# A change to a kernel

A Trainium2 kernel in raw Bass. Each change is traced through the code before it is run; then its result is given, and at the end why.

## The inputs

From the reference program:

~~~python
D_MODEL = 1024
BATCH = 1
SEQ = 512
DEPTH = 2
CHUNK = 64
HEAD_DIM = 64
NORM_EPS = 1e-6
D_FF = 2816
A_HEADS = 4
A_LEFT_CHUNKS = 8
A_REL_PAST = 128
A_REL_SIZE = CHUNK + A_REL_PAST
B_HEADS = 4
B_CONV = 4
C_Q_HEADS = 8
C_KV_HEADS = 2
C_WINDOW = 128
C_WINDOW_CHUNKS = C_WINDOW // CHUNK
ROPE_THETA = 10000.0
N_BRANCH = 3
N_ADA = 9
A_W = A_HEADS * HEAD_DIM
B_W = B_HEADS * HEAD_DIM
C_QW = C_Q_HEADS * HEAD_DIM
C_KVW = C_KV_HEADS * HEAD_DIM
IN_SIZES = (A_W, A_W, A_W, 3 * B_W, B_W, B_HEADS, B_HEADS, C_QW, C_KVW, C_KVW, N_BRANCH * D_MODEL)
IN_TOTAL = 3 * A_W + 4 * B_W + 2 * B_HEADS + C_QW + 2 * C_KVW + N_BRANCH * D_MODEL
F32 = jnp.float32
kernel_name = 'hybrid_chunk_causal_encoder_block'
_drawn_inputs = setup_inputs
def setup_inputs(seed: int = 0) -> dict:
    key = jax.random.key(seed)
    ks = jax.random.split(key, 24)
    def nrm(k, shape, scale):
        return jax.random.normal(k, shape, jnp.float32) * scale
    def gain(k, shape):
        return 1.0 + 0.05 * jax.random.normal(k, shape, jnp.float32)
    dt = jnp.exp(jax.random.uniform(ks[12], (DEPTH, B_HEADS), jnp.float32, math.log(1e-3), math.log(1e-1)))
    return {
        'x': nrm(ks[0], (BATCH, SEQ, D_MODEL), 1.0),
        'c': nrm(ks[1], (BATCH, D_MODEL), 1.0),
        'ada_w': nrm(ks[2], (DEPTH, D_MODEL, N_ADA * D_MODEL), 0.5 * D_MODEL ** -0.5),
        'ada_b': nrm(ks[3], (DEPTH, N_ADA * D_MODEL), 0.1),
        'ffn1_norm_g': gain(ks[4], (DEPTH, D_MODEL)),
        'ffn1_w_in': nrm(ks[5], (DEPTH, D_MODEL, 2 * D_FF), D_MODEL ** -0.5),
        'ffn1_w_out': nrm(ks[6], (DEPTH, D_FF, D_MODEL), D_FF ** -0.5),
        'mix_norm_g': gain(ks[7], (DEPTH, D_MODEL)),
        'mix_w_in': nrm(ks[8], (DEPTH, D_MODEL, IN_TOTAL), D_MODEL ** -0.5),
        'a_rel_bias': nrm(ks[9], (DEPTH, A_HEADS, A_REL_SIZE), 0.5),
        'b_conv_w': nrm(ks[10], (DEPTH, B_CONV, 3 * B_W), B_CONV ** -0.5),
        'b_a_log': jnp.log(jax.random.uniform(ks[11], (DEPTH, B_HEADS), jnp.float32, 1.0, 16.0)),
        'b_dt_bias': dt + jnp.log(-jnp.expm1(-dt)),
        'b_norm_g': gain(ks[13], (DEPTH, HEAD_DIM)),
        'c_sinks': nrm(ks[14], (DEPTH, C_Q_HEADS), 1.0),
        'w_up_a': nrm(ks[15], (DEPTH, A_W, D_MODEL), A_W ** -0.5),
        'w_up_b': nrm(ks[16], (DEPTH, B_W, D_MODEL), B_W ** -0.5),
        'w_up_c': nrm(ks[17], (DEPTH, C_QW, D_MODEL), C_QW ** -0.5),
        'mix_w_out': nrm(ks[18], (DEPTH, D_MODEL, D_MODEL), D_MODEL ** -0.5),
        'ffn2_norm_g': gain(ks[19], (DEPTH, D_MODEL)),
        'ffn2_w_in': nrm(ks[20], (DEPTH, D_MODEL, 2 * D_FF), D_MODEL ** -0.5),
        'ffn2_w_out': nrm(ks[21], (DEPTH, D_FF, D_MODEL), D_FF ** -0.5),
        'final_norm_g': gain(ks[22], (D_MODEL,)),
    }
def setup_inputs(seed=0):
    import zlib
    import numpy as np
    out = dict(_drawn_inputs(seed))
    spreads = {}
    factors = {'ffn1_norm_g': 5.019,
     'mix_norm_g': 3.318,
     'a_rel_bias': 3.478,
     'b_norm_g': 6.765,
     'c_sinks': 46.651,
     'ffn2_norm_g': 5.062}
    for name, (base, spread) in spreads.items():
        noise = np.random.default_rng([zlib.crc32(name.encode()), seed]).standard_normal(out[name].shape)
        drawn = base * np.exp(spread * noise) if base else spread * noise
        out[name] = jnp.asarray(drawn.astype(out[name].dtype))
    for name, factor in factors.items():
        out[name] = (out[name] * factor).astype(out[name].dtype)
    return out
~~~

## The kernel

This version passes the check below. Parts that the changes do not touch are left out, as marked.

~~~python
from contextlib import ExitStack
import numpy as np
import concourse.bass as bass
from concourse import mybir
F32 = mybir.dt.float32
F32R = mybir.dt.float32r
ALU = mybir.AluOpType
ACT = mybir.ActivationFunctionType
AX = mybir.AxisListType
P = 128
D_MODEL, SEQ, DEPTH = 1024, 512, 2
CHUNK, HEAD = 64, 64
D_FF = 2816
EPS = 1e-6
KD = D_MODEL // P
TT = SEQ // P
NCH = SEQ // CHUNK
F_HALF = (12, 10)
KMAX = max(F_HALF)
ADA_FIRST, ADA_LAYER, ADA_MAIN = 16, 72, 56
ADA_LOTS = KD
RAW = 4
UNITS = 180
# ... lines 24 to 40 left out
HALF = CHUNK // 2
# ... lines 42 to 46 left out
    def __init__(self, sem, per_layer, credit=0):
        self.sem, self.per_layer, self.credit = sem, per_layer, credit
    def at(self, layer, n):
        return layer * self.per_layer + (n + self.credit)
def encoder_kernel(nc, a, out):
    ctx = ExitStack()
    with ctx:
        base = [16512]
        def place(name, shape, dt, at=None):
# ... lines 56 to 69 left out
        wh = place("wh", [P, 2, KMAX * P], F32R)
        wl = place("wl", [P, 2, KMAX * P], F32R)
# ... lines 72 to 78 left out
        final_g = place("final_g", [P, KD], F32)
# ... lines 80 to 82 left out
        gate_eff = place("gate_eff", [P, KD], F32)
        ident = place("ident", [P, P], F32)
        ones_mean = place("ones_mean", [P, P], F32)
        eps = place("eps", [P, 3], F32)
# ... lines 87 to 107 left out
        root_tok = place("root_tok", [P, TT], F32)
        rstd_tok = place("rstd_tok", [P, TT], F32)
# ... lines 110 to 113 left out
        ssq = place("ssq", [P, SEQ], F32)
        sq = place("sq", [P, 2, SEQ], F32)
# ... lines 116 to 118 left out
        hh = place("hh", [P, KMAX, SEQ], F32R, A0)
        hl = place("hl", [P, KMAX, SEQ], F32R, A0 + KMAX * 2048)
# ... lines 121 to 154 left out
        PS = ctx.enter_context(nc.psum_tensor("PS", [P, 8, SEQ], F32))
# ... lines 156 to 159 left out
        def sig(name, per_layer=0, credit=0):
            return Signal(ctx.enter_context(nc.semaphore(name)), per_layer, credit)
        arrived = [sig(f"arrived{j}", 16 * UNITS // RAW) for j in range(RAW)]
        hi_ready = sig("hi_ready", UNITS, RAW)
        lo_ready = sig("lo_ready", UNITS, RAW)
        unit_done = sig("unit_done", UNITS, 2)
# ... lines 166 to 192 left out
        norm_mm = sig("norm_mm", 3)
        rstd_mm = sig("rstd_mm", 3)
        root_done = sig("root_done", 3)
        rstd_done = sig("rstd_done", 3)
# ... lines 197 to 202 left out
        hl_done = sig("hl_done", 44)
        x_done = sig("x_done", 40, 2)
        sq_done = sig("sq_done", 24)
        ssq_done = sig("ssq_done", 18)
# ... lines 207 to 277 left out
        o_lo = sig("o_lo", 8)
        sig_done = sig("sig_done", 8)
        merge_step = sig("merge_step", 16)
        up_part = sig("up_part", 16)
        mg_part = sig("mg_part", 8)
# ... lines 283 to 288 stand in the diff
        def half_columns(m, lv, which):
            return m[:, :, :].rearrange("p s (b two w) -> p (s b) two w", two=2, w=2 ** lv)[:, :, which, :]
        def half_bank(bank, lv):
            return PS[:, bank, 0:8 * HALF].rearrange("p (b w) -> p b w", w=2 ** lv)
        def norm_index(l, s):
# ... lines 294 to 299 stand in the diff
        def _(e):
            e.dma_start(ones_mean[:, :], a["ones_mean"]).then_inc(mean_in.sem, 16)
            e.dma_start(cond_k[:, :], a["c_k"]).then_inc(cond_k_in.sem, 16)
            for j in range(KD // 2):
                e.dma_start(x[:, 2 * j:2 * j + 2, :], a["x"][:, 2 * j:2 * j + 2, :]).then_inc(x_in[j].sem, 16)
            e.dma_start(ident_q[:, :], a["ident_q"]).then_inc(consts_in.sem, 16)
            for t, src in ((eps, "eps"), (ident, "ident"), (ada_b, "ada_b"), (final_g, "final_g")):
# ... lines 307 to 310 left out
            def load(l, m, j, src, K, norms=0):
                if norms and j < 2:
                    e.wait_ge(shift_mm.sem, norms)
                n = l * UNITS + (4 * m + j + 1)
                e.wait_ge(hi_ready.sem, n)
                e.wait_ge(lo_ready.sem, n)
                e.dma_start(raw[:, j, 0:K * P], src).then_inc(arrived[j].sem, 16)
            for l in range(DEPTH):
                def ffn(first, name):
                    m0 = first // RAW
                    for half, F in enumerate(F_HALF):
                        start = l == 0 and first == 0 and half == 0
                        if start:
                            for j in range(4):
                                if j < 2:
                                    ada_lot(j)
                                elif j == 2:
# ... lines 328 to 336 left out
                        norms = 0 if half or start else norm_index(l, first // SUB) + 1
                        with e.Fori(1 - half, F // 2) as i:
                            for j in range(4):
                                load(l, m0 + i, j, a[name + "_in"][l * 44 + F_HALF[0] * 2 * half + 4 * i + j], KD, norms)
                        m0 += F // 2
                        with e.Fori(0, 2) as i:
                            for j in range(4):
                                load(l, m0 + i, j, a[f"{name}_out{half}"][l * 8 + 4 * i + j], F)
                        m0 += 2
                ffn(0, "ffn1")
                e.wait_ge(x_done.sem, x_done.at(l, 0))
# ... lines 348 to 352 left out
                for j in range(4):
                    load(l, MIX // RAW, j, a["mix_in"][l * 44 + j], KD)
                with e.Fori(1, 11) as i:
                    for j in range(4):
                        load(l, MIX // RAW + i, j, a["mix_in"][l * 44 + 4 * i + j], KD, norm_index(l, 1) + 1)
                with e.Fori(0, 2) as i:
                    for j in range(4):
                        load(l, U_UP // RAW + i, j, a["mix_up"][l * 8 + 4 * i + j], KD)
                with e.Fori(0, 2) as i:
# ... lines 362 to 370 stand in the diff
        def _(e):
            e.wait_ge(arrived[3].sem, 16)
            for t, src in ((tri, "tri"), (same_chunk, "same_chunk"), (tri_c, "tri_c"), (later_c, "later_c"), (ident_c, "ident_c"),
                           (cos, "cos"),
                           (sin, "sin"), (c_mask, "c_mask"), (a_mask, "a_mask")):
# ... lines 376 to 380 left out
            def load_rotated(l, i):
# ... lines 382 to 386 left out
                for p0 in range(0, P, 32):
                    p1 = p0 + 32 if p0 % 64 == 0 else p0 - 32
                    e.dma_start(sq[p0:p0 + 32, i % 2, :], ct[i][p1:p1 + 32, :]).then_inc(rot_in[i % 2].sem, 16)
            def spread_rows(l):
                e.wait_ge(rows_done.sem, rows_done.at(l, 2))
                for c in range(2):
                    for dst, r in ((g_rows, slice(0, 4)), (b_rows, slice(32, 36))):
# ... lines 394 to 398 left out
                for c in range(2):
                    half = slice(64 * c, 64 * c + 64)
                    for dst, src, there in ((gb[half, :], g_rows[c:c + 1].rearrange("c t s j -> c (t s j)"), gb_in),
                                            (bb[half, :], b_rows[c:c + 1].rearrange("c t s j -> c (t s j)"), bb_in)):
                        e.dma_start(dst, src.broadcast_to([64, 16 * CHUNK])).then_inc(there.sem, 16)
# ... lines 404 to 420 left out
        def _(e):
            def unit(l, n, j, K, bank, xh, xl, waits=None, ks=None, used=False):
                ks = range(K) if ks is None else ks
                if ks[0] == 0:
                    e.wait_ge(lo_ready.sem, n + (1 + RAW))
                for k in ks:
                    if waits is not None:
                        waits(k)
                    for w, v in ((wh, xh), (wh, xl), (wl, xh)):
                        mm = e.matmul(PS[:, bank, :], w[:, j % 2, k * P:(k + 1) * P], v[:, k, :],
                                      start=(k == 0 and w is wh and v is xh), stop=(k == K - 1 and w is wl))
                    if used and k < K - 1:
                        mm.then_inc(row_used.sem, 1)
                if ks[-1] == K - 1:
                    mm.then_inc(unit_done.sem, 1)
# ... lines 436 to 444 left out
            def first_pair(l, n, banks, s):
                for step in range(KD + LAG):
                    if (l, s) == (0, 0) and 1 <= step < KD - 1:
                        first_sums(step + 1)
                    for j, k, terms in ((0, step, 0), (1, step - LAG, None), (0, step, 1)):
                        if not 0 <= k < KD:
                            continue
                        if k == 0:
                            e.wait_ge(lo_ready.sem, n + (j + 1 + RAW))
# ... lines 454 to 462 left out
                        if k == KD - 1 and terms != 0:
                            mm.then_inc(unit_done.sem, 1)
            def spread():
# ... lines 466 to 468 left out
                mm.then_inc(rstd_mm.sem, 1)
            def token_sums(v, first, last):
                for t in range(TT):
                    for g in range(4):
                        mm = e.matmul(PS[32 * g:32 * g + 32, 6, t:t + 1], v[:, t * P + 32 * g:t * P + 32 * g + 32],
                                      ones_mean[:, 0:1], start=first and t == 0, stop=last and t == TT - 1,
                                      skip_group_check=True)
                return mm
            def first_units(l, n, banks, s):
# ... lines 478 to 485 left out
                mm.then_inc(norm_mm.sem, 1)
                unit(l, n, 0, KD, banks[0], yh, yl, row_there, range(3, 5))
                e.wait_ge(rstd_done.sem, rstd_done.at(l, s + 1))
# ... lines 489 to 507 left out
            def norm(l, s):
                e.wait_ge(ssq_done.sem, ssq_done.at(l, 6 * (s + 1)))
                token_sums(ssq[:, :], True, False)
                e.wait_ge(sq_done.sem, sq_done.at(l, 8 * (s + 1)))
                mm = token_sums(sq[:, 1, :], False, True)
                mm.then_inc(norm_mm.sem, 1)
                if (l, s) == (0, 0):
                    e.wait_ge(cond_done.sem, 1)
                    first_sums(0)
                e.wait_ge(rstd_done.sem, rstd_done.at(l, s + 1))
                spread()
                if (l, s) == (0, 0):
                    first_sums(1)
            def ffn(l, s, first):
                base_f = 22 * (s // 2)
                n0 = first
                for half, F in enumerate(F_HALF):
                    def in_unit(i, j):
                        n = l * UNITS + 4 * i + (n0 + j)
                        f = l * 44 + 2 * i + (base_f + F_HALF[0] * half + j // 2)
                        e.wait_ge((h_done if j % 2 else silu_done).sem, f + 1)
                        unit(l, n, j, KD, (0, 2, 1, 3)[j], uh, ul)
                    if half == 0:
                        e.wait_ge(h_done.sem, h_done.at(l, base_f - 1))
                        if (l, s) == (0, 0):
                            first_pair(l, l * UNITS + n0, (0, 2), s)
                            in_unit(0, 2)
                        else:
                            first_units(l, l * UNITS + n0, (0, 2), s)
                            e.wait_ge(silu_done.sem, silu_done.at(l, base_f))
                            third_unit(l, l * UNITS + n0, s, 1)
                        in_unit(0, 3)
                    with e.Fori(1 - half, F // 2) as i:
                        for j in range(4):
# ... lines 542 to 556 stand in the diff
                    unit(l, l * UNITS + (MIX + m), m, KD, m % 4, uh, ul)
                at_quarter = [0]
                def gates(quarters):
                    for _ in range(quarters):
                        g, part = divmod(at_quarter[0], 4)
                        at_quarter[0] += 1
                        m = gate_unit(g)
                        if part == 0:
                            if g == 18:
                                e.wait_ge(exp_done.sem, exp_done.at(l, TT - 1))
                            elif g == 23:
# ... lines 568 to 570 left out
                        unit(l, l * UNITS + (MIX + m), m, KD, gate_bank(g), uh, ul,
                             ks=range(2 * part, 2 * part + 2))
                def proj_a(i, ks=range(KD)):
                    if ks[0] == 0:
                        e.wait_ge(in_done.sem, in_done.at(l, M_A + i))
                    unit(l, l * UNITS + (MIX + M_A + i), M_A + i, KD, 7, uh, ul, ks=ks)
                e.wait_ge(in_done.sem, l * 44 + 2)
                first_units(l, l * UNITS + MIX, (0, 1), 1)
                e.wait_ge(in_done.sem, in_done.at(l, -1))
                third_unit(l, l * UNITS + MIX, 1, 2)
# ... lines 581 to 691 left out
                def state_to_outputs(n):
                    for s in HALVES_IN_TURN:
# ... lines 694 to 696 left out
                        e.matmul(PS[r, 6 + n % 2, o0:o0 + CHUNK], st[r, n, pair, :],
                                 bp[r, pair, n * CHUNK:(n + 1) * CHUNK], start=n < 2 and pair == 0, stop=False,
                                 skip_group_check=True)
# ... lines 700 to 883 left out
                for d in range(KD):
                    n = l * UNITS + (U_UP + d)
                    e.wait_ge(mg_used.sem, l * 8 + (d + 1))
                    e.wait_ge(lo_ready.sem, n + (1 + RAW))
                    for b, ks in ((2, range(4, 8)), (1, range(2, 4)), (0, range(0, 2))):
# ... lines 889 to 891 left out
                        for k in ks:
                            for w, v in ((wh, oh), (wh, ol), (wl, oh)):
                                mm = e.matmul(PS[:, 3 * (d % 2) + b, :], w[:, d % 2, k * P:(k + 1) * P], v[:, k, :],
                                              start=(k == ks[0] and w is wh and v is oh),
                                              stop=(k == ks[-1] and w is wl))
                        mm.then_inc((up_part if b else unit_done).sem, 1)
                def m_there(k):
                    e.wait_ge(ml_done.sem, ml_done.at(l, k + 1))
                def out_unit(d):
                    e.wait_ge(x_done.sem, x_done.at(l, out_index(l, 1, 0, d) - 1))
                    n = l * UNITS + U_OUT + d
                    if d != 1:
                        unit(l, n, d, KD, 6 + d % 2, uh, ul, m_there if d == 0 else None)
                        return
                    e.wait_ge(hi_ready.sem, n + (1 + RAW))
                    for k in range(KD):
                        for v in (uh, ul):
                            e.matmul(PS[:, 7, :], wh[:, 1, k * P:(k + 1) * P], v[:, k, :], start=k == 0 and v is uh,
                                     stop=False)
                    e.wait_ge(lo_ready.sem, n + (1 + RAW))
                    for k in range(KD):
                        mm = e.matmul(PS[:, 7, :], wl[:, 1, k * P:(k + 1) * P], uh[:, k, :], start=False, stop=k == KD - 1)
                    mm.then_inc(unit_done.sem, 1)
                for d in range(KD):
                    out_unit(d)
            e.wait_ge(mean_in.sem, 16)
            for _ in range(WAKE):
                e.matmul(PS[:, 3, 0:P], ones_mean[:, :], ones_mean[:, :], start=True, stop=True)
            e.wait_ge(consts_in.sem, 16 * 6)
            norm(0, 0)
            for l in range(DEPTH):
# ... lines 923 to 929 stand in the diff
                for j in range(4):
                    if last and to_norm and j == 3:
                        pass
                    elif j < 2:
                        split(l, m0, i, j + 2, K)
                    elif not last:
                        split(l, m0 + 1, i, j - 2, K)
                    elif nxt is not None:
                        split(l, m0 + 1, i, j - 2, nxt)
                    use(i, j)
            peeled = 1 if deferred is not None or bodies == 2 else 0
            if deferred is not None:
# ... lines 942 to 948 left out
            elif peeled:
                body(0, False)
            if bodies > 2:
                with e.Fori(peeled, bodies - 1) as i:
# ... lines 953 to 955 left out
        def _(e):
            def split(l, m0, i, j, K):
                e.wait_ge(arrived[j].sem, l * (16 * UNITS // RAW) + 16 * i + 16 * (m0 + 1))
                e.wait_ge(unit_done.sem, l * UNITS + 4 * i + (4 * m0 + j + 1))
                e.activation(wh[:, j % 2, 0:K * P], raw[:, j, 0:K * P], ACT.Copy).then_inc(hi_ready.sem, 1)
            def multiplied(l, n, i=0):
                e.wait_ge(unit_done.sem, l * UNITS + 4 * i + (n + 3))
            def square(l, s, d):
                if d >= 3:
                    e.wait_ge(ssq_done.sem, ssq_done.at(l, 6 * (s + 1) + d - 2))
                e.activation(ssq[:, :] if d == 0 else sq[:, d % 2, :], x[:, d, :], ACT.Square).then_inc(sq_done.sem, 1)
            def scaled(l, s, d):
                if d == 0:
                    e.wait_ge(mods_done.sem, mods_done.at(l, s + 1))
                e.activation(scaled_rows(s)[0][:, d, :], x[:, d, :], ACT.Identity, scale=scale_eff[:, d:d + 1],
                             bias=eps[:, 2:3]).then_inc(yh_done.sem, 1)
            def root(l, s):
                e.wait_ge(norm_mm.sem, norm_mm.at(l, s + 1))
                e.activation(root_tok[:, :], PS[:, 6, 0:TT], ACT.Sqrt, bias=eps[:, 0:1]).then_inc(root_done.sem, 1)
            def norm(l, s, n):
                q = norm_index(l, s)
                split(l, n // 4, 0, 1, KD)
                root(l, s)
                e.wait_ge(rstd_mm.sem, rstd_mm.at(l, s + 1))
                e.activation(h32[:, 1, :], PS[:, 6, :], ACT.Copy).then_inc(rstd_kept.sem, 1)
                split(l, n // 4, 0, 2, KD)
                for k in range(KD):
                    if k < KD - 1:
                        e.wait_ge(row_used.sem, (KD - 1) * q + k + 1)
                    else:
                        multiplied(l, n + 1)
                    e.wait_ge(t_done.sem, t_done.at(l, 8 * s + k + 1))
                    e.activation(uh[:, k, :], t_buf[:, k % 4, :], ACT.Identity, bias=mod[:, k:k + 1])\
                        .then_inc(uh_done.sem, 1)
                split(l, n // 4, 0, 3, KD)
            def ffn(l, s, first, last):
                base_f = 22 * (s // 2)
                for half, F in enumerate(F_HALF):
                    f0 = base_f + F_HALF[0] * half
                    def use_in(i, j):
                        multiplied(l, first + j, i)
                        f = l * 44 + 2 * i + (f0 + j // 2)
                        if apart and isinstance(i, int) and (i, j) == (0, 0):
                            e.wait_ge(scaled_out.sem, 2 * norm_index(l, s) + 1)
                            e.wait_ge(shift_done.sem, 2 * norm_index(l, s) + 2)
                            e.activation(silu_s[:, 0, :], silu_s[:, 0, :], ACT.Silu, bias=shift_out[:, 0:1])\
                                .then_inc(silu_done.sem, 1)
                        elif j % 2 == 0:
                            e.wait_ge(h_done.sem, f + 1)
                            e.activation(silu_s[:, j // 2, :], PS[:, j // 2, :], ACT.Silu).then_inc(silu_done.sem, 1)
                        else:
                            e.wait_ge(h_done.sem, f + 3)
                            dst = hh[:, bass.ds(2 * i + j // 2, 1), :].rearrange("p a n -> p (a n)")
                            e.activation(dst, h32[:, j // 2, :], ACT.Copy).then_inc(hh_done.sem, 1)
                    apart = half == 0 and (l, s) != (0, 0)
# ... lines 1011 to 1017 stand in the diff
                            e.wait_ge(x_done.sem, x_done.at(l, out_index(l, s, half, d) + 1))
                            square(l, s, d)
                            if not last_norm:
                                scaled(*next_norm, d)
                    next_norm = (l, 1) if s == 0 else (l + 1, 0)
                    last_norm = next_norm[0] == DEPTH
# ... lines 1024 to 1029 stand in the diff
                    split(l, (n + 2) // 4, 0, (n + 2) % 4, KD)
                def project(m, dst, bank):
                    if m < 2:
                        e.wait_ge(scaled_out.sem, 2 * norm_index(l, 1) + m + 1)
                        e.wait_ge(shift_done.sem, 2 * norm_index(l, 1) + 2)
                        e.activation(dst, dst, ACT.Identity, bias=shift_out[:, m:m + 1]).then_inc(in_done.sem, 1)
                        return
                    ahead(MIX + m)
                    multiplied(l, MIX + m)
                    e.activation(dst, PS[:, bank, :], ACT.Silu if m in (6, 7) else ACT.Copy).then_inc(in_done.sem, 1)
                def projected_a(i):
                    multiplied(l, MIX + M_A + i)
# ... lines 1042 to 1045 left out
                def gate_step(g):
# ... lines 1047 to 1049 left out
                    multiplied(l, MIX + m)
                    if g >= 2:
                        e.wait_ge(gate_out[g % 2].sem, gate_out[g % 2].at(l, 16 * (g // 2)))
                    hold = (gate_hold, ssq)[g % 2]
# ... lines 1054 to 1058 left out
                def ab_nonlinear():
# ... lines 1060 to 1065 left out
                    e.activation(sc[:, 112:128], sc[:, 96:112], ACT.Ln, bias=eps[:, 1:2]).then_inc(ab_a.sem, 1)
# ... lines 1067 to 1075 left out
                for m in range(14):
# ... lines 1077 to 1083 left out
                    if 8 <= m <= 11:
# ... lines 1085 to 1088 left out
                        e.activation(sq[:, i % 2, :], bp[:, i, :], ACT.Square).then_inc(l2_sq.sem, 1)
# ... lines 1090 to 1135 left out
                for i in range(2):
                    e.activation(sq[:, i, :], bp[:, 4 + i, :], ACT.Square).then_inc(on_sq.sem, 1)
# ... lines 1138 to 1153 left out
                for t in range(TT):
# ... lines 1155 to 1158 left out
                    for h in range(8):
                        score = PS[:, 2 * (t % 2) + h // 4, (h % 4) * P:(h % 4 + 1) * P] if t else sco[:, h, cols]
                        e.activation(sco[:, h, cols], score, ACT.Exp, scale=HEAD ** -0.5 if t else 1.0,
                                     bias=mx[:, 16 + h:17 + h], accum_out=mx[:, 32 + h:33 + h])
# ... lines 1163 to 1232 left out
                for d in range(KD):
# ... lines 1234 to 1237 left out
                    e.wait_ge(x_done.sem, x_done.at(l, out_index(l, 1, 0, d) + 1))
                    square(l, 1, d)
                    scaled(l, 2, d)
            e.sem_inc(hi_ready.sem, RAW)
# ... lines 1242 to 1247 left out
            e.activation(warm[:, 0:1], eps[:, 0:1], ACT.Sqrt)
            root(0, 0)
            def first_row(k):
# ... lines 1251 to 1254 left out
                e.activation(uh[:, k, :], xn[k][:, :], ACT.Identity, scale=scale_eff[:, k:k + 1], bias=mod[:, k:k + 1])\
                    .then_inc(uh_done.sem, 1)
                e.activation(first_t[k % 4], xn[k][:, :], ACT.Identity, scale=scale_eff[:, k:k + 1],
                             bias=mod[:, k:k + 1]).then_inc(t_done.sem, 1)
# ... lines 1259 to 1268 left out
            for l in range(DEPTH):
                if l:
                    norm(l, 0, 0)
                ffn(l, 0, 0, False)
                norm(l, 1, SUB)
# ... lines 1274 to 1280 stand in the diff
            def split(l, m0, i, j, K):
                e.wait_ge(hi_ready.sem, l * UNITS + 4 * i + (4 * m0 + j + 1 + RAW))
                TTo(wl[:, j % 2, 0:K * P], raw[:, j, 0:K * P], wh[:, j % 2, 0:K * P], ALU.subtract)\
                    .then_inc(lo_ready.sem, 1)
            def multiplied(l, n, i=0):
                e.wait_ge(unit_done.sem, l * UNITS + 4 * i + (n + 3))
            def add_square(l, s, d, every=False):
                if d == 0 or (d == KD - 1 and not every):
                    return
                e.wait_ge(sq_done.sem, sq_done.at(l, 8 * (s + 1) + d + 1))
                if d >= 2:
                    e.wait_ge(ssq_done.sem, ssq_done.at(l, 6 * (s + 1) + d - 1))
                TTo(ssq[:, :], ssq[:, :], sq[:, d % 2, :], ALU.add)\
                    .then_inc((ssq_done if d < KD - 1 else ssq_all).sem, 1)
            def scaled_lo(l, s, d):
                e.wait_ge(yh_done.sem, 8 * norm_index(l, s) + d + 1)
                yh, yl = scaled_rows(s)
                STT(out=yl[:, d, :], in0=x[:, d, :], scalar=scale_eff[:, d:d + 1], in1=yh[:, d, :],
                    op0=ALU.mult, op1=ALU.subtract).then_inc(yl_done.sem, 1)
            def inverse_root(l, s):
                e.wait_ge(root_done.sem, root_done.at(l, s + 1))
                e.reciprocal(rstd_tok[:, :], root_tok[:, :]).then_inc(rstd_done.sem, 1)
            def shift_and_scale(l, s):
                e.wait_ge(ada_step.sem, ada_step.at(l, (0, 32, 56)[s]))
                q, v = bass.ds(l * 3 + s, 1), bass.ds(l * 72 + 24 * s, 16)
                TTo(mod[:, :], ada_sum[:, v], ada_b[:, v], ALU.add).then_inc(mod_done.sem, 1)
# ... lines 1307 to 1311 left out
            def norm(l, s, n):
                q = norm_index(l, s)
                scaled_lo(l, s, KD - 1)
                inverse_root(l, s)
                split(l, n // 4, 0, 1, KD)
                e.wait_ge(rstd_kept.sem, q + 1)
                def scaled(k):
                    if k >= 4:
                        e.wait_ge(ul_done.sem, ul_done.at(l, 8 * s + k - 3))
                    STT(out=t_buf[:, k % 4, :], in0=x[:, k, :], scalar=scale_eff[:, k:k + 1], in1=h32[:, 1, :],
                        op0=ALU.mult, op1=ALU.mult).then_inc(t_done.sem, 1)
                for k in range(4):
                    scaled(k)
                split(l, n // 4, 0, 2, KD)
                for k in range(KD):
                    e.wait_ge(uh_done.sem, uh_done.at(l, 8 * s + k + 1))
                    STT(out=ul[:, k, :], in0=t_buf[:, k % 4, :], scalar=mod[:, k:k + 1], in1=uh[:, k, :],
                        op0=ALU.add, op1=ALU.subtract).then_inc(ul_done.sem, 1)
                    if k + 4 < KD:
                        scaled(k + 4)
                split(l, n // 4, 0, 3, KD)
                e.wait_ge(shift_mm.sem, q + 1)
                for j in range(2):
                    c = slice(j * HALF, (j + 1) * HALF)
                    STT(out=pick[:, c], in0=PS[:, 7, c], scalar=1.0, in1=ident_q[:, :], op0=ALU.mult, op1=ALU.mult,
                        accum_out=shift_out[:, j:j + 1]).then_inc(shift_done.sem, 1)
            def times_root(l, n, banks, dsts):
                for j in range(2):
                    multiplied(l, n + j)
                    TTo(dsts[j], h32[:, 1, :], PS[:, banks[j], :], ALU.mult).then_inc(scaled_out.sem, 1)
            def ada_unit(l, pair, j, u):
                e.wait_ge(ada_in[j].sem, l * (16 * ADA_LAYER // 2) + 16 * pair + 16)
                STT(out=ada_raw[:, j, :], in0=ada_raw[:, j, :], scalar=1.0, in1=cond[:, :], op0=ALU.mult, op1=ALU.mult,
# ... lines 1345 to 1349 left out
            def gate_mods(l, s):
                e.wait_ge(ada_step.sem, ada_step.at(l, (8, 32, 56)[s]))
                v = bass.ds(l * 72 + (24 * s + 16), KD)
                TTo(gate_sum[:, :], ada_sum[:, v], ada_b[:, v], ALU.add).then_inc(gate_sum_done.sem, 1)
                e.wait_ge(gate_sum_done.sem, gate_sum_done.at(l, s + 1))
                TS(gate_eff[:, :], gate_sum[:, :], 1.0 if s == 1 else 0.5, None, ALU.mult)\
                    .then_inc(gate_mods_done.sem, 1)
                e.wait_ge(gate_mods_done.sem, gate_mods_done.at(l, s + 1))
# ... lines 1358 to 1363 stand in the diff
                    f0 = base_f + F_HALF[0] * half
                    def use_in(i, j):
                        if j % 2 == 0:
                            return
                        f = l * 44 + 2 * i + (f0 + j // 2)
                        multiplied(l, first + j, i)
                        e.wait_ge(silu_done.sem, f + 3)
                        if apart and isinstance(i, int) and (i, j) == (0, 1):
                            e.wait_ge(scaled_out.sem, 2 * norm_index(l, s) + 2)
                            e.wait_ge(shift_done.sem, 2 * norm_index(l, s) + 2)
                            STT(out=h32[:, 0, :], in0=h32[:, 0, :], scalar=shift_out[:, 1:2], in1=silu_s[:, 0, :],
                                op0=ALU.add, op1=ALU.mult).then_inc(h_done.sem, 1)
# ... lines 1376 to 1380 left out
                        TTo(hl[:, slot, :].rearrange("p a n -> p (a n)"), h32[:, j // 2, :],
                            hh[:, slot, :].rearrange("p a n -> p (a n)"), ALU.subtract).then_inc(hl_done.sem, 1)
                        if s == 0:
                            for b in range(2):
                                ada_main(l, 2 * i + (j // 2 + 16 * half), b)
                        elif half == 0:
                            ada_next(l, i + ADA_MAIN // 2, j // 2)
                    apart = half == 0 and (l, s) != (0, 0)
                    n = first
                    steps(e, l, first, 2 * F, KD, F, split, use_in, False,
                          (lambda: times_root(l, n, (0, 2), (silu_s[:, 0, :], h32[:, 0, :]))) if apart else None)
                    first += 2 * F
                    if half == 0:
                        gate_mods(l, s)
                    next_norm = (l, 1) if s == 0 else (l + 1, 0)
                    to_norm = half == 1 and next_norm[0] < DEPTH
# ... lines 1397 to 1402 stand in the diff
                            scaled_lo(*next_norm, 4 * i + j - 1)
                        if half == 1:
                            add_square(l, s, 4 * i + j, to_norm)
                        if s == 0 and (half == 0 or i == 0):
                            ada_main(l, 2 * i + (j // 2 + 12 + 14 * half), j % 2)
                        elif s == 2 and half == 0 and j % 2:
                            ada_next(l, i + (ADA_MAIN // 2 + 6), j // 2)
                    steps(e, l, first, 8, F, None if half == 1 and not to_norm else KD, split, use_out, to_norm)
                    first += 8
            def mixing(l):
                def ahead(n):
                    split(l, (n + 2) // 4, 0, (n + 2) % 4, KD)
                def ab_decay():
                    e.wait_ge(ab_a.sem, ab_a.at(l, 4))
                    STT(out=sc[:, 192:208], in0=sc[:, 64:80], scalar=0.0, in1=sc[:, 112:128], op0=ALU.max, op1=ALU.add)\
                        .then_inc(ab_v.sem, 1)
                    e.wait_ge(ab_v.sem, ab_v.at(l, 3))
                    STT(out=by_t(0), in0=by_t(192), scalar=-1.0,
                        in1=sc[:, 224:228].unsqueeze(1).broadcast_to([P, TT, 4]), op0=ALU.mult, op1=ALU.mult)\
# ... lines 1422 to 1425 left out
                by_s = lambda m: m.unsqueeze(1).broadcast_to([P, 8, CHUNK])
                pair_of = lambda m, q: m[:, 512 * q:512 * q + 512].rearrange("p (s n) -> p s n", s=8)
                def differences(q):
                    e.wait_ge(gb_in.sem, gb_in.at(l, 32))
                    TTo(lT[q][:, :, :], pair_of(gb, q), sc[:, 128 + 8 * q:136 + 8 * q].unsqueeze(2)
                        .broadcast_to([P, 8, CHUNK]), ALU.subtract).then_inc(diff_step.sem, 1)
                    e.wait_ge(diff_step.sem, diff_step.at(l, q + 1))
                    TTo(lT[q][:, :, :], lT[q][:, :, :], by_s(later_c[:, :]), ALU.add).then_inc(diff_done.sem, 1)
# ... lines 1434 to 1438 left out
                for m in range(14):
# ... lines 1440 to 1446 left out
                    if m >= 10:
                        i = m - 10
                        e.wait_ge(l2_root.sem, l2_root.at(l, i + 1))
                        e.reciprocal(h32[:, i % 2, :], h32[:, i % 2, :]).then_inc(l2_inv.sem, 1)
# ... lines 1451 to 1471 left out
                    if m == 6:
                        TTo(a_bias[:, :, :], a_bias[:, :, :], a_mask[:, :].unsqueeze(1).broadcast_to([P, 4, 2 * P]),
                            ALU.add).then_inc(bias_masked.sem, 1)
# ... lines 1475 to 1477 left out
                    if m == 7:
# ... lines 1479 to 1481 left out
                        TTo(by_t(64), sc[:, 32:64].rearrange("p (t s) -> p t s", t=TT)[:, :, 0:4],
                            small[:, 0:4].unsqueeze(1).broadcast_to([P, TT, 4]), ALU.add).then_inc(ab_v.sem, 1)
# ... lines 1484 to 1522 left out
                def rope(i):
                    e.wait_ge(rot_in[i % 2].sem, rot_in[i % 2].at(l, 64 * (i // 2 + 1)))
                    TTo(sq[:, i % 2, :], sq[:, i % 2, :], sin[:, :], ALU.mult).then_inc(rot_step.sem, 1)
                    TTo(ct[i][:, :], ct[i][:, :], cos[:, :], ALU.mult).then_inc(rot_step.sem, 1)
                    e.wait_ge(rot_step.sem, rot_step.at(l, 2 * i + 2))
                    TTo(ct[i][:, :], ct[i][:, :], sq[:, i % 2, :], ALU.add).then_inc(rope_done.sem, 1)
# ... lines 1529 to 1547 left out
                for q in range(PAIRS):
# ... lines 1549 to 1570 left out
                    for lv in range(LEVELS):
# ... lines 1572 to 1586 left out
                        if lv >= 1:
                            e.wait_ge(z_mm.sem, z_mm.at(l, 5 * q + lv))
                            if lv < LEVELS - 1:
                                first = half_columns(Tm, lv, 0)
                                TTo(first, first, half_bank(7, lv), ALU.subtract).then_inc(tm_done.sem, 1)
# ... lines 1592 to 1620 left out
                def normalised(i):
                    e.wait_ge(on_root.sem, on_root.at(l, i + 1))
                    e.reciprocal(h32[:, i, :], h32[:, i, :]).then_inc(on_step.sem, 1)
# ... lines 1624 to 1632 left out
                def score_maxima_c(t):
                    e.wait_ge(s_mm.sem, s_mm.at(l, t + 1))
                    scores = PS[:, 2 * (t % 2):2 * (t % 2) + 2, :].rearrange("p b (c n) -> p (b c) n", c=4)
                    if t == 0:
                        STT(out=sco[:, :, 0:P], in0=scores, scalar=HEAD ** -0.5,
                            in1=c_mask[:, :].unsqueeze(1).broadcast_to([P, 8, P]),
                            op0=ALU.mult, op1=ALU.add).then_inc(bias_done.sem, 1)
# ... lines 1640 to 1648 left out
                def probs_c(t):
                    cols = slice((t % 2) * P, (t % 2 + 1) * P)
                    e.wait_ge(exp_done.sem, exp_done.at(l, t + 1))
                    TTo(mx[:, 48:56], mx[:, 32:40], mx[:, 40:48], ALU.add).then_inc(s_step.sem, 1)
                    e.wait_ge(s_step.sem, s_step.at(l, 5 * t + 4))
                    e.reciprocal(mx[:, 56:64], mx[:, 48:56]).then_inc(s_step.sem, 1)
# ... lines 1655 to 1681 left out
                def scaled_scores_a(t):
# ... lines 1683 to 1688 left out
                    STT(out=sA[:, :, near:w], in0=PS[:, 0:4, near:w], scalar=HEAD ** -0.5,
                        in1=a_bias[:, :, 256 - (w - near):256], op0=ALU.mult, op1=ALU.add).then_inc(bias_done.sem, 1)
# ... lines 1691 to 1694 left out
                def probs_a(t):
                    w = (t + 1) * P
                    e.wait_ge(exp_done.sem, exp_done.at(l, 4 + t + 1))
                    e.reciprocal(mx[:, 56:60], mx[:, 32:36]).then_inc(s_step.sem, 1)
# ... lines 1699 to 1717 left out
                for d in range(KD):
# ... lines 1719 to 1727 left out
                    TTo(up_m[:, 1, :], up_m[:, 1, :], up_m[:, 2, :], ALU.add).then_inc(merge_step.sem, 1)
# ... lines 1729 to 1734 left out
                    TTo(up_m[:, 3 + d % 2, :], up_m[:, 0, :], up_m[:, 1, :], ALU.add).then_inc(merge_step.sem, 1)
# ... lines 1736 to 1760 left out
            def first_sums(k):
# ... lines 1762 to 1768 left out
                TTo(mod[:, k:k + 1], ada_sum[:, k:k + 1], ada_b[:, k:k + 1], ALU.add).then_inc(first_mods.sem, 1)
                STT(out=scale_eff[:, k:k + 1], in0=ada_sum[:, KD + k:KD + k + 1], scalar=norm_g[:, 0, k:k + 1],
                    in1=scale_0[:, k:k + 1], op0=ALU.mult, op1=ALU.add).then_inc(first_mods.sem, 1)
# ... lines 1772 to 1779 left out
            e.wait_ge(rstd_mm.sem, 1)
# ... lines 1781 to 1793 left out
            for l in range(DEPTH):
                if l:
                    norm(l, 0, 0)
                ffn(l, 0, 0, False)
                norm(l, 1, SUB)
# ... lines 1799 to 1809 stand in the diff
    return np.ascontiguousarray(w.transpose(0, 3, 2, 1, 4)).reshape(-1, P, K // P * P)
def _cols(v):
    v = v.reshape(v.shape[:-1] + (v.shape[-1] // P, P))
    return np.ascontiguousarray(np.moveaxis(v, -1, 0))
def _layout(i):
    f32 = np.float32
    L = DEPTH
    i = {k: np.asarray(v) for k, v in i.items()}
    o = {}
    o["x"] = _cols(i["x"].reshape(SEQ, D_MODEL)).transpose(0, 2, 1)
    o["c"] = i["c"].reshape(1, D_MODEL)
    first = i["ada_w"][0, :, 0:2 * D_MODEL].reshape(KD, P, 2, KD, 4, HALF)
    o["ada_first"] = np.ascontiguousarray(first.transpose(3, 1, 0, 4, 2, 5)).reshape(KD, P, KD, 4, CHUNK)
# ... lines 1823 to 1827 left out
    o["final_g"] = _cols(i["final_norm_g"])
    F = D_FF // P
    pairs = np.stack([np.arange(D_FF).reshape(F, P), D_FF + np.arange(D_FF).reshape(F, P)], 1).reshape(-1)
# ... lines 1831 to 1892 left out
~~~

## The check

Each version is built for the chip and then run in the instruction-level simulator with its race detector on. The run must end, and the outputs must be finite and agree with the reference within bounds. A version can fail by a data race, a semaphore race, a deadlock, NaN or inf, wrong values, a read of memory that it has not written, or a refusal by the build. The simulator fills memory that was never written with NaN and refuses most reads of bytes that still belong to an earlier tile.

## Change 1, to the kernel above

~~~diff
--- before.py
+++ after.py
@@ -283,6 +283,10 @@
         mg_used = sig("mg_used", 8, 2)
         mh_done = sig("mh_done", 8)
         ml_done = sig("ml_done", 8)
+        half_mm = sig("half_mm")
+        x_half = sig("x_half")
+        sq_half = sig("sq_half")
+        ssq_half = sig("ssq_half")
         out_ready = sig("out_ready")
         out_done = [sig(f"out_done{j}") for j in range(2)]
         block = ctx.enter_context(nc.Block())
@@ -294,6 +298,10 @@
             return 3 * l + s - 1
         def scaled_rows(s):
             return (hh, hl) if s == 2 else (uh, ul)
+        def tokens_of(h):
+            return slice(h * SEQ // 2, (h + 1) * SEQ // 2)
+        def ends_here(l, s, half):
+            return (l, s, half) == (DEPTH - 1, 2, 1)
         def out_index(l, sub, half, d):
             return (0, 16, 24)[sub] + (8 * half if sub != 1 else 0) + d
         @block.sync
@@ -362,9 +370,11 @@
                     for j in range(4):
                         load(l, U_OUT // RAW + i, j, a["mix_out"][l * 8 + 4 * i + j], KD)
                 ffn(2 * SUB, "ffn2")
-            for d in range(KD):
-                e.wait_ge(out_ready.sem, d + 1)
-                e.dma_start(out[:, d, :], x[:, d, :]).then_inc(out_done[d % 2].sem, 16)
+            for h in range(2):
+                for d in range(0, KD, 2):
+                    e.wait_ge(out_ready.sem, KD * h + d + 2)
+                    e.dma_start(out[:, d:d + 2, tokens_of(h)], x[:, d:d + 2, tokens_of(h)])\
+                        .then_inc(out_done[d // 2 % 2].sem, 16)
             for j in range(2):
                 e.wait_ge(out_done[j].sem, 16 * KD // 2)
         @block.gpsimd
@@ -542,15 +552,61 @@
                             in_unit(i, j)
                     n0 += 2 * F
                     fs = base_f + (F_HALF[0] if half == 0 else 22)
-                    with e.Fori(0, 2) as i:
+                    def out_unit(i, j):
+                        n = l * UNITS + 4 * i + (n0 + j)
+                        e.wait_ge(x_done.sem, l * 40 + 4 * i + (out_index(l, s, half, j) + 1))
+                        def h_there(k):
+                            if k >= F - 2:
+                                e.wait_ge(hl_done.sem, hl_done.at(l, fs - (F - 1 - k)))
+                        unit(l, n, j, F, 4 + j % 2, hh, hl, h_there if j == 0 else None)
+                    if ends_here(l, s, half):
                         for j in range(4):
-                            n = l * UNITS + 4 * i + (n0 + j)
-                            e.wait_ge(x_done.sem, l * 40 + 4 * i + (out_index(l, s, half, j) + 1))
-                            def h_there(k):
-                                if k >= F - 2:
-                                    e.wait_ge(hl_done.sem, hl_done.at(l, fs - (F - 1 - k)))
-                            unit(l, n, j, F, 4 + j % 2, hh, hl, h_there if j == 0 else None)
+                            out_unit(0, j)
+                        for j in range(2):
+                            out_unit(1, j)
+                        last_units(l, n0, F)
+                    else:
+                        with e.Fori(0, 2) as i:
+                            for j in range(4):
+                                out_unit(i, j)
                     n0 += 8
+            def half_sums(h):
+                for i, v in enumerate((ssq[:, :], sq[:, 1, :])):
+                    for t in (2 * h, 2 * h + 1):
+                        for g in range(4):
+                            mm = e.matmul(PS[32 * g:32 * g + 32, 6 + h, t:t + 1], v[:, t * P + 32 * g:t * P + 32 * g + 32],
+                                          ones_mean[:, 0:1], start=i == 0 and t == 2 * h, stop=i == 1 and t == 2 * h + 1,
+                                          skip_group_check=True)
+                mm.then_inc(norm_mm.sem, 1)
+            def half_spread(h):
+                e.wait_ge(rstd_done.sem, rstd_done.at(DEPTH, h + 1))
+                for t in (2 * h, 2 * h + 1):
+                    mm = e.matmul(PS[:, 6 + h, t * P:(t + 1) * P], rstd_tok[:, t:t + 1].broadcast_to([P, P]), ident[:, :],
+                                  start=True, stop=True)
+                mm.then_inc(rstd_mm.sem, 1)
+            def last_units(l, n0, F):
+                for h in range(2):
+                    for j in range(2, 4):
+                        n = l * UNITS + 4 + n0 + j
+                        if h == 0:
+                            e.wait_ge(lo_ready.sem, n + (1 + RAW))
+                            e.wait_ge(x_done.sem, l * 40 + 4 + (out_index(l, 2, 1, j) + 1))
+                        for k in range(F):
+                            if (h, j, k) == (1, 2, 3):
+                                e.wait_ge(ssq_half.sem, 1)
+                                e.wait_ge(sq_half.sem, 2)
+                                half_sums(0)
+                            if (h, j, k) == (1, 2, 7):
+                                half_spread(0)
+                            for w, v in ((wh, hh), (wh, hl), (wl, hh)):
+                                mm = e.matmul(PS[:, 4 + j % 2, tokens_of(h)], w[:, j % 2, k * P:(k + 1) * P],
+                                              v[:, k, tokens_of(h)], start=(k == 0 and w is wh and v is hh),
+                                              stop=(k == F - 1 and w is wl))
+                        mm.then_inc((unit_done if h else half_mm).sem, 1)
+                e.wait_ge(ssq_done.sem, ssq_done.at(l, 18))
+                e.wait_ge(sq_done.sem, sq_done.at(l, 24))
+                half_sums(1)
+                half_spread(1)
             def mixing(l):
                 def proj(m):
                     e.wait_ge(in_done.sem, l * 44 + (m + 1))
@@ -923,7 +979,6 @@
                 ffn(l, 0, 0)
                 mixing(l)
                 ffn(l, 2, 2 * SUB)
-            norm(DEPTH, 0)
         def steps(e, l, first, count, K, nxt, split, use, to_norm=False, deferred=None):
             bodies, m0 = count // 4, first // 4
             def body(i, last):
@@ -1011,7 +1066,10 @@
                     steps(e, l, first, 2 * F, KD, F, split, use_in, False, (lambda: None) if apart else None)
                     first += 2 * F
                     def use_out(i, j):
-                        if half == 1:
+                        if ends_here(l, s, half) and 4 * i + j >= KD - 2:
+                            if j == 3:
+                                last_squares(l)
+                        elif half == 1:
                             d = 4 * i + j
                             if d == 1:
                                 e.activation(warm[:, 0:1], eps[:, 0:1], ACT.Sqrt)
@@ -1024,6 +1082,21 @@
                     steps(e, l, first, 8, F, None if half == 1 and last_norm else KD, split, use_out,
                           half == 1 and not last_norm)
                     first += 8
+            def half_root(h):
+                e.wait_ge(norm_mm.sem, norm_mm.at(DEPTH, h + 1))
+                e.activation(root_tok[:, 2 * h:2 * h + 2], PS[:, 6 + h, 2 * h:2 * h + 2], ACT.Sqrt, bias=eps[:, 0:1])\
+                    .then_inc(root_done.sem, 1)
+            def last_squares(l):
+                for h in range(2):
+                    for d in (KD - 2, KD - 1):
+                        if h == 0:
+                            e.wait_ge(ssq_done.sem, ssq_done.at(l, 12 + d - 2))
+                            e.wait_ge(x_half.sem, d - (KD - 3))
+                        else:
+                            e.wait_ge(x_done.sem, x_done.at(l, out_index(l, 2, 1, d) + 1))
+                        e.activation(sq[:, d % 2, tokens_of(h)], x[:, d, tokens_of(h)], ACT.Square)\
+                            .then_inc((sq_done if h else sq_half).sem, 1)
+                    half_root(h)
             def mixing(l):
                 e.wait_ge(layer_in.sem, layer_in.at(l, 80))
                 def ahead(n):
@@ -1274,7 +1347,6 @@
                 mixing(l)
                 norm(l, 2, 2 * SUB)
                 ffn(l, 2, 2 * SUB, True)
-            root(DEPTH, 0)
         @block.vector
         def _(e):
             TTo, TS, STT = e.tensor_tensor, e.tensor_scalar, e.scalar_tensor_tensor
@@ -1358,6 +1430,42 @@
             def residual(l, s, half, d, bank):
                 STT(out=x[:, d, :], in0=PS[:, bank, :], scalar=gate_eff[:, d:d + 1], in1=x[:, d, :],
                     op0=ALU.mult, op1=ALU.add).then_inc(x_done.sem, 1)
+            def half_inverse(h):
+                e.wait_ge(root_done.sem, root_done.at(DEPTH, h + 1))
+                e.reciprocal(rstd_tok[:, 2 * h:2 * h + 2], root_tok[:, 2 * h:2 * h + 2]).then_inc(rstd_done.sem, 1)
+            def final_rows(h, rows):
+                c = tokens_of(h)
+                for d in rows:
+                    STT(out=x[:, d, c], in0=x[:, d, c], scalar=final_g[:, d:d + 1], in1=PS[:, 6 + h, c],
+                        op0=ALU.mult, op1=ALU.mult).then_inc(out_ready.sem, 1)
+            def last_rows(l, first):
+                def residual_half(h, d):
+                    c = tokens_of(h)
+                    STT(out=x[:, d, c], in0=PS[:, 4 + d % 2, c], scalar=gate_eff[:, d:d + 1], in1=x[:, d, c],
+                        op0=ALU.mult, op1=ALU.add).then_inc((x_done if h else x_half).sem, 1)
+                def add_square_half(h):
+                    c = tokens_of(h)
+                    TTo(ssq[:, c], ssq[:, c], sq[:, 0, c], ALU.add).then_inc((ssq_done if h else ssq_half).sem, 1)
+                e.wait_ge(half_mm.sem, 1)
+                residual_half(0, KD - 2)
+                e.wait_ge(sq_half.sem, 1)
+                e.wait_ge(ssq_done.sem, ssq_done.at(l, 17))
+                add_square_half(0)
+                e.wait_ge(half_mm.sem, 2)
+                residual_half(0, KD - 1)
+                half_inverse(0)
+                e.wait_ge(rstd_mm.sem, rstd_mm.at(DEPTH, 1))
+                final_rows(0, range(0, 3))
+                multiplied(l, first + 2)
+                residual_half(1, KD - 2)
+                final_rows(0, range(3, KD))
+                e.wait_ge(sq_done.sem, sq_done.at(l, 23))
+                add_square_half(1)
+                multiplied(l, first + 3)
+                residual_half(1, KD - 1)
+                half_inverse(1)
+                e.wait_ge(rstd_mm.sem, rstd_mm.at(DEPTH, 2))
+                final_rows(1, range(KD))
             def ffn(l, s, first, last):
                 base_f = 22 * (s // 2)
                 for half, F in enumerate(F_HALF):
@@ -1397,6 +1505,10 @@
                     if to_norm:
                         shift_and_scale(*next_norm)
                     def use_out(i, j):
+                        if ends_here(l, s, half) and 4 * i + j >= KD - 2:
+                            if j == 3:
+                                last_rows(l, first + 4)
+                            return
                         multiplied(l, first + j, i)
                         residual(l, s, half, 4 * i + j, 4 + j % 2)
                         if to_norm and 4 * i + j:
@@ -1799,11 +1911,6 @@
                 mixing(l)
                 norm(l, 2, 2 * SUB)
                 ffn(l, 2, 2 * SUB, True)
-            inverse_root(DEPTH, 0)
-            e.wait_ge(rstd_mm.sem, 3 * DEPTH + 1)
-            for d in range(KD):
-                STT(out=x[:, d, :], in0=x[:, d, :], scalar=final_g[:, d:d + 1], in1=PS[:, 6, :],
-                    op0=ALU.mult, op1=ALU.mult).then_inc(out_ready.sem, 1)
 def _units(w, cols):
     L, K, _ = w.shape
     w = w[:, :, cols].reshape(L, K // P, P, len(cols) // P, P)
~~~

### Trace

1. Hunks in order.
 - New semaphores `half_mm`, `x_half`, `sq_half`, `ssq_half`, all with per-layer 0 and credit 0.
 - `tokens_of(h)` is columns 0:256 or 256:512; `ends_here` is true only for (l, s, half) = (1, 2, 1).
 - The sync queue stores two rows by half a sequence, waiting on `out_ready` and counting on `out_done`.
 - TensorE: `out_unit`, `half_sums`, `half_spread` and `last_units` use banks 4 to 7; `norm(DEPTH, 0)` is removed.
 - ScalarE: `last_squares` and `half_root` replace the last two squares and `root(DEPTH, 0)`.
 - VectorE: `last_rows` replaces the last two residuals, the last add and the final scaling.

2. Output stores. For h = 0 the waits are 2, 4, 6, 8; for h = 1 they are 10, 12, 14, 16. VectorE raises `out_ready` 8 times per half, in row order, so each wait covers both of its rows. `d // 2 % 2` gives 0, 1, 0, 1 per half, so four DMAs and 64 counts per semaphore, and `16 * KD // 2` is 64. This balances.

3. TensorE unit order. `out_unit(0, 0..3)` and `out_unit(1, 0..1)` cover d = 0..5, and `last_units` covers d = 6 and 7. Its `n = l * UNITS + 4 + n0 + j` equals the old n at i = 1. `half_mm` gets 2 increments (h = 0) and `unit_done` gets 2 (h = 1), so the unit total is unchanged. The weight slots are freed only by the h = 1 pass, which is also the last reader.

4. The old base counts are needed for the new waits. `Signal.at` gives `layer * per_layer + n` for `ssq_done` and `sq_done`, whose credit is 0. The opening `norm(0, 0)` waits for `ssq_done` 6 and `sq_done` 8, so one round has been counted before layer 0's first round. `square(l, s, d)` waits for `ssq_done.at(l, 6 * (s + 1) + d - 2)`: for (1, 2, d) that is 18 + 18 + d - 2 = 34 + d. So the last round starts from `ssq_done` 36. `add_square(1, 2, d)` waits for `sq_done` 24 + 24 + d + 1 = 49 + d, so it starts from 48. The removed `norm(DEPTH, 0)` waited for 36 + 6 = 42 and 48 + 8 = 56.

5. Do the new waits use those bases? In `last_units`, `ssq_done.at(l, 18)` with l = 1 is 36, and `sq_done.at(l, 24)` is 48. Both are the values at the start of the round, not its end. The d = 0..5 squares take `sq_done` to 54, and the h = 1 squares of `last_squares` make 55 and 56; adds d = 1..5 take `ssq_done` to 41, and `add_square_half(1)` makes 42. The two TensorE waits are therefore satisfied before the last squares exist.

6. Does anything else order `half_sums(1)`? Its predecessors on TensorE are the h = 1 matmuls. The last one raises `unit_done`; only then does VectorE pass `multiplied(l, first + 3)` and run `residual_half(1, KD - 1)`, which raises `x_done`; only then does ScalarE write `sq[:, 1, 256:512]` for d = 7. TensorE, meanwhile, goes straight to `half_sums(1)`, which reads `ssq[:, 256:512]` and `sq[:, 1, 256:512]`. The earlier waits in the unit, `ssq_half` 1, `sq_half` 2 and `rstd_done` 7, cover half 0 only. The next wait, `rstd_done.at(DEPTH, 2)` = 8, comes after the reads. Nothing orders ScalarE's write of `sq` against TensorE's read, nor VectorE's write of `ssq` in `add_square_half(1)`. This is a data race, and the likely values read are row 5's squares where row 7's belong.

7. The other waits of the same kind. `add_square_half(1)` waits for `sq_done.at(l, 23)` = 47, against 55 for row 6's second-half square. VectorE reads `sq[:, 0, 256:512]` with no order against ScalarE's write; an earlier `rstd_mm` 7 does not cover the h = 1 square. `add_square_half(0)` waits for `ssq_done.at(l, 17)` = 35, against 41 for the add of row 5 that last wrote `ssq`. That is a read after write on one engine with no effective wait on the producer; the Trainium skill's VectorE page says its drain does not make such a read safe. The intervening `residual_half` narrows the timing but is no semaphore on that write.

8. `last_squares` at h = 0 waits for `ssq_done` 18 + 12 + d - 2 = 34 and 35, also already met. For d = 6, is slot 0 still being read by add 4? Add 5 waited for add 4's count before it ran, and `x_half` 1 is raised later in VectorE's order, so slot 0 is covered. For d = 7, slot 1 was read by add 5, and neither `x_half` 2 nor the weak wait names that add's completion; only VectorE's FIFO stands there.

9. Bank sharing. `residual_half(0, 6)` reads bank 4, columns 0:256, after `half_mm` 1. TensorE's h = 1, j = 2 matmuls at k = 0..2 write bank 4, columns 256:512, before the `ssq_half` wait at k = 3. Nothing orders these two engines on that bank, though the whole j = 3 half unit lies between them in time. Bank 5 closes: `half_spread(0)` waits for `rstd_done` 7, which follows `residual_half(0, 7)` through `sq_half`, `norm_mm` and `root_done`.

10. Progress and legality. `norm_mm` 7 and 8, `root_done` 7 and 8, `rstd_done` 7 and 8 and `rstd_mm` 7 and 8 follow six earlier norms, so no cycle appears. `final_rows` takes one PSUM input. The added sums stay within quadrants and one bank, as in `token_sums`. No new SBUF tensor is placed.

11. Weighing. The step 7 access on `ssq` may come first. The `half_sums(1)` read against ScalarE's last square is unordered on every schedule, since that square itself depends on TensorE's preceding signal. Wrong second-half norms would follow too, but the race detector is expected to speak first. The forecast is a data race.

Verdict before the run: it fails with a data race (chance of passing: 3 in 100).

### Result

The version failed with a data race.

~~~text
PsumBankConflict: PSUM bank conflict (core 0): PE WRITE(PS) and the earlier DVE READ(PS) both use PSUM bank 4, partitions 0-31, and nothing orders them: the earlier instruction is DVE instruction #1596 and engine PE is only synchronized with DVE instructions through #1594.
Prior Instruction I-17015 : DVE TensorScalarPtr wait:S[half_mm]>=1 out=[dt.float32@x_49_set+3072:[[4096, 128], [1, 256]]] in=[dt.float32@PS_set+2048:[[4096, 128], [1, 256]], dt.float32@gate_eff_66_set+6:[[8, 128], [1, 1]], dt.float32@x_49_set+3072:[[4096, 128], [1, 256]]] op0=AluOpType.mult reverse0=False op1=AluOpType.add reverse1=False apply_transpose=False is_tensor_scalar_addr=False is_scalar_tensor_tensor=True is_tensor_tensor_scan=False negate_second_output=False  update:S[x_half]++1
Current Instruction I-10885 :  PE Matmult out=[dt.float32@PS_set+2304:[[4096, 128], [1, 256]]] in=[dt.float32r@hh_101_set+256:[[6144, 128], [1, 256]], dt.float32r@wh_53_set:[[3072, 128], [1, 128]]] start_tensor_calc=True stop_tensor_calc=False tile_size=(128, 128) tile_position=(0, 0) 
~~~

## Trying a fix

Step 9: DVE #1596 is residual_half(0, 6), reading bank 4; the PE matmul is h=1, j=2, k=0 at column 256, synchronized only through #1594. It needs x_half first. Steps 5, 7 and 8 name short waits; true values: 40/41, 41, 55, and 42 with 56.

~~~diff
--- before.py
+++ after.py
@@ -592,4 +592,6 @@
                             e.wait_ge(lo_ready.sem, n + (1 + RAW))
                             e.wait_ge(x_done.sem, l * 40 + 4 + (out_index(l, 2, 1, j) + 1))
+                        else:
+                            e.wait_ge(x_half.sem, j - 1)
                         for k in range(F):
                             if (h, j, k) == (1, 2, 3):
@@ -604,6 +606,6 @@
                                               stop=(k == F - 1 and w is wl))
                         mm.then_inc((unit_done if h else half_mm).sem, 1)
-                e.wait_ge(ssq_done.sem, ssq_done.at(l, 18))
-                e.wait_ge(sq_done.sem, sq_done.at(l, 24))
+                e.wait_ge(ssq_done.sem, ssq_done.at(l, 24))
+                e.wait_ge(sq_done.sem, sq_done.at(l, 32))
                 half_sums(1)
                 half_spread(1)
@@ -1091,5 +1093,5 @@
                     for d in (KD - 2, KD - 1):
                         if h == 0:
-                            e.wait_ge(ssq_done.sem, ssq_done.at(l, 12 + d - 2))
+                            e.wait_ge(ssq_done.sem, ssq_done.at(l, 18 + d - 2))
                             e.wait_ge(x_half.sem, d - (KD - 3))
                         else:
@@ -1450,5 +1452,5 @@
                 residual_half(0, KD - 2)
                 e.wait_ge(sq_half.sem, 1)
-                e.wait_ge(ssq_done.sem, ssq_done.at(l, 17))
+                e.wait_ge(ssq_done.sem, ssq_done.at(l, 23))
                 add_square_half(0)
                 e.wait_ge(half_mm.sem, 2)
@@ -1460,5 +1462,5 @@
                 residual_half(1, KD - 2)
                 final_rows(0, range(3, KD))
-                e.wait_ge(sq_done.sem, sq_done.at(l, 23))
+                e.wait_ge(sq_done.sem, sq_done.at(l, 31))
                 add_square_half(1)
                 multiplied(l, first + 3)
~~~

x_half 1 and 2 order both half residuals before TensorE rewrites banks 4 and 5. The other waits now reach the last round's counts. Their producers run before them: row 5's add gives 41, the two second-half squares 55 and 56, the last add 42, so no cycle appears. A count resting on left-out lines or a further fault in the split tail is the remaining risk; a pass is likely. Chance of passing: 87 in 100.

The patched version passed the check.

The pass confirms that `x_half` 1 before the h = 1 matmuls of j = 2 closes the bank 4 conflict; the patched version was not run on a chip. What is given up is the overlap of those matmuls with `residual_half(0, KD - 2)`. `x_half` 2 adds no order, since bank 5 was closed already through `half_spread(0)`. The five raised waits were not run alone, so the pass proves none of them singly.

## Why change 1 failed

The rule, in the message and on the Trainium skill's PSUM page, goes by bank and 32-partition quadrant, not by address, so disjoint columns do not help. Before the change each row had one unit and one residual, and the loop body that is now `out_unit` waited for the `x_done` count of the residual two rows back before it wrote that bank again. The change kept such a wait in `last_units` only under `if h == 0`.

A chip is exposed too: an overlap raises `PSUM_COLLISION` and can spoil the read. The j = 3 half unit makes overlap need a late VectorE.

The trace in hindsight. The forecast of a data race was right, but it rested first on a pair other than the reported one: steps 6 and 11 lead with `half_sums(1)`, while the reported bank 4 pair stands in step 9, which holds. Step 11 does not rank that pair, and its "The step 7 access on `ssq` may come first" did not come about.

Step 7 is false where it says that `add_square_half(0)` has "no effective wait on the producer". Its wait for `sq_half` 1 follows `x_half` 1, which `residual_half(0, KD - 2)` raises after the add of row 5 in VectorE's order. The Trainium skill's VectorE page also counts one intervening VectorE instruction as removing the stale read. Step 8 makes the same slip for d = 7: `x_half` 2 is raised after the add of row 5 in VectorE's order, so that wait covers slot 1 just as `x_half` 1 covers slot 0.

The recounts of steps 4 and 5 hold: the round starts at `ssq_done` 36 and `sq_done` 48 and ends at 42 and 56. The failing run does not test the weak waits of steps 5 to 8, and the patched version has none of them.

To carry over. When a unit is split into column halves so that another engine drains one half while TensorE fills the other, check the order by PSUM bank and quadrant, from the first matmul of the second half. Recount every hand-written semaphore target against the count that the round it means has reached at that point.
